# A change to a kernel

A Trainium2 kernel in raw Bass. Each change is traced through the code before it is run; then its result is given, and at the end why.

## The inputs

From the reference program:

~~~python
D_MODEL = 1024
BATCH = 1
SEQ = 512
DEPTH = 1
DEC_BATCH = 8
DEC_SEQ = 4
PAST_LEN = 4096
PAGE_SIZE = 128
MIX_W = D_MODEL
HEAD_DIM = 64
RET_HEADS = (MIX_W // 2) // HEAD_DIM
RET_W = RET_HEADS * HEAD_DIM
MOBA_HEADS = (MIX_W - RET_W) // HEAD_DIM
MOBA_W = MOBA_HEADS * HEAD_DIM
RET_CHUNK = 128
MOBA_BLOCK = 256
MOBA_TOPK = 3
MOBA_Q_CHUNK = 16
D_FF = -(-8 * D_MODEL // (3 * 256)) * 256
ROPE_BASE = 10000.0
NORM_EPS = 1e-6
IN_COLS = 4 * RET_W + 3 * MOBA_W
SPLITS = (RET_W, 2 * RET_W, 3 * RET_W, 4 * RET_W, 4 * RET_W + MOBA_W, 4 * RET_W + 2 * MOBA_W)
kernel_name = 'hybrid_retention_moba_adaln_step'
_drawn_inputs = setup_inputs
def setup_inputs(seed: int = 0) -> dict:
    key = jax.random.key(seed)
    ks = jax.random.split(key, 24)
    f32 = jnp.float32
    n_pages = PAST_LEN // PAGE_SIZE
    n_pool = (DEC_BATCH * n_pages * 5) // 4
    def nrm(k, shape, s):
        return jax.random.normal(k, shape, f32) * s
    page_table = jax.random.permutation(ks[6], n_pool)[:DEC_BATCH * n_pages].reshape(DEC_BATCH, n_pages).astype(jnp.int32)
    return {
        'x_prompt': nrm(ks[0], (BATCH, SEQ, D_MODEL), 1.0),
        'x_sample': nrm(ks[1], (DEC_BATCH, DEC_SEQ, D_MODEL), 1.0),
        'cache_k': nrm(ks[2], (DEPTH, n_pool, PAGE_SIZE, MOBA_HEADS, HEAD_DIM), 1.0),
        'cache_v': nrm(ks[3], (DEPTH, n_pool, PAGE_SIZE, MOBA_HEADS, HEAD_DIM), 1.0),
        'state_ret': nrm(ks[4], (DEPTH, DEC_BATCH, RET_HEADS, HEAD_DIM, HEAD_DIM), 0.3),
        'page_table': page_table,
        'c_prompt': nrm(ks[5], (BATCH, D_MODEL), 1.0),
        'c_sample': nrm(ks[7], (DEC_BATCH, D_MODEL), 1.0),
        'norm1_w': 1.0 + nrm(ks[8], (DEPTH, D_MODEL), 0.05),
        'norm2_w': 1.0 + nrm(ks[9], (DEPTH, D_MODEL), 0.05),
        'final_w': 1.0 + nrm(ks[10], (D_MODEL,), 0.05),
        'w_mod': nrm(ks[11], (DEPTH, D_MODEL, 6 * D_MODEL), 0.5 * D_MODEL ** -0.5),
        'b_mod': nrm(ks[12], (DEPTH, 6 * D_MODEL), 0.01),
        'w_in': nrm(ks[13], (DEPTH, D_MODEL, IN_COLS), D_MODEL ** -0.5),
        'ret_gn_w': 1.0 + nrm(ks[14], (DEPTH, RET_W), 0.05),
        'moba_norm_w': 1.0 + nrm(ks[15], (DEPTH, MOBA_W), 0.05),
        'w_out': nrm(ks[16], (DEPTH, MIX_W, D_MODEL), MIX_W ** -0.5),
        'w_gate': nrm(ks[17], (DEPTH, D_MODEL, D_FF), D_MODEL ** -0.5),
        'w_up': nrm(ks[18], (DEPTH, D_MODEL, D_FF), D_MODEL ** -0.5),
        'w_down': nrm(ks[19], (DEPTH, D_FF, D_MODEL), D_FF ** -0.5),
    }
def setup_inputs(seed=0):
    import zlib
    import numpy as np
    out = dict(_drawn_inputs(seed))
    spreads = {}
    factors = {'norm2_w': 3.696, 'ret_gn_w': 8.0, 'moba_norm_w': 5.166}
    for name, (base, spread) in spreads.items():
        noise = np.random.default_rng([zlib.crc32(name.encode()), seed]).standard_normal(out[name].shape)
        drawn = base * np.exp(spread * noise) if base else spread * noise
        out[name] = jnp.asarray(drawn.astype(out[name].dtype))
    for name, factor in factors.items():
        out[name] = (out[name] * factor).astype(out[name].dtype)
    return out
~~~

## The kernel

This version passes the check below. Parts that the changes do not touch are left out, as marked.

~~~python
from contextlib import ExitStack
import numpy as np
import concourse.bass as bass
from concourse import mybir
F32, F32R, I32 = mybir.dt.float32, mybir.dt.float32r, mybir.dt.int32
ALU, ACT, AX = mybir.AluOpType, mybir.ActivationFunctionType, mybir.AxisListType
P = 128
DM = 1024
T = 512
NB_SEQ, TS = 8, 4
S = NB_SEQ * TS
HD = 64
H = 8
HP = H // 2
W = H * HD
PAST, PAGE, BLOCK, TOPK = 4096, 128, 256, 3
NPAGE = PAST // PAGE
NBLK = PAST // BLOCK
GRP = 4
NGRP = NPAGE // GRP
ROWS = PAGE // 32
DFF = 2816
KT = DM // P
FT = DFF // P
TT = T // P
# ... lines 26 to 29 left out
CHUNK = 256
NIN = (4 * W + 3 * W) // CHUNK
NMOD = 6 * DM // CHUNK
# ... lines 33 to 98 left out
def decoder_step(nc, x_prompt, x_sample, cache_k, cache_v, state_ret, page_table, c_prompt, c_sample,
# ... lines 100 to 104 left out
    def sem(name):
        return persist.enter_context(nc.semaphore(name))
# ... lines 107 to 115 left out
    ident, ones = C("ident"), C("ones")
# ... lines 117 to 124 left out
    kidx = sb("kidx", [P, NB_SEQ * NGRP], I32)
    kix = [sb(f"kix{i}", [P, 1], I32) for i in range(4)]
# ... lines 127 to 148 left out
    zs = sb2("zs", [S, NIN * CHUNK])
# ... lines 150 to 154 left out
    zT = tmp("zT", [P, 28, T])
# ... lines 156 to 183 left out
    qbb = tmp("qbb", [P, W // 32, S])
    kbb = tmp("kbb", [P, W // 32, S])
# ... lines 186 to 188 left out
    qbd = [tmp(f"qbd{i}", [P, W // 32, 32]) for i in range(2)]
# ... lines 190 to 214 left out
    gmod2 = xs
    era4.close()
    era3.close()
    bank = [persist.enter_context(nc.psum_tensor(f"bank{i}", [P, 512], F32)) for i in range(8)]
# ... lines 219 to 221 left out
    s_w = [sem(f"w_loaded{i}") for i in range(2)]
# ... lines 223 to 228 left out
    s_mev, s_mtp, s_mp = sem("mod_copied+2"), sem("mod_turned+1"), sem("mod_pair_kept+1")
    s_silu, s_ctp, s_ct, s_vtp = sem("c_silu"), sem("c_turned"), sem("cT_ready"), sem("vec_turned")
    s_sqd, s_rin, s_xn, s_xsn = sem("squares"), sem("rms_inverse"), sem("x_normed"), sem("xs_normed")
    s_xt, s_stg, s_hhi, s_hlo = sem("act_turned"), sem("act_staged"), sem("act_hi"), sem("act_lo")
    s_xst, s_hs = sem("xs_turned"), sem("asT_ready")
    s_vt1, s_vt2 = sem("values_turned"), sem("values_copied")
# ... lines 235 to 241 left out
    s_kst, s_vst, s_sst = sem("k_prompt_stored"), sem("v_prompt_stored"), sem("ret_sample_stored")
    s_srot, s_sqt, s_sqe, s_sa = sem("s_rotated"), sem("s_qk_turned"), sem("s_qkT"), sem("s_scores")
    s_sad, s_so, s_soc, s_sot = sem("s_decayed"), sem("s_out"), sem("s_out_copied"), sem("s_out_turned")
    s_ssq, s_srs, s_srn, s_srt = sem("s_squares"), sem("s_rstd"), sem("s_normed"), sem("s_norm_turned")
# ... lines 246 to 252 stand in the diff
    s_gt, s_mx, s_mxt, s_rm = sem("gates"), sem("part_max"), sem("part_max_turned"), sem("row_max")
    s_mb, s_nb, s_ex, s_tp = sem("max_spread"), sem("exp_bias"), sem("exps"), sem("probs_turned")
    s_te, s_rsm, s_den, s_vd = sem("probsT_copied"), sem("part_den"), sem("denominators"), sem("page_used")
# ... lines 256 to 264 left out
    s_fh, s_fl = sem("ff_hi"), sem("ff_lo+1")
    s_spr = sem("s_ffn_product")
    s_ssl, s_smt, s_sme = sem("s_ffn_silu"), sem("s_ffn_turned"), sem("s_ffn_aT")
# ... lines 268 to 274 left out
    KD = (8, 8, 6)
    B_IN = NMA // 2
    B_MODB = B_IN + NIN // 2
    B_OUT = B_MODB + 1
    B_FFN = B_OUT + 2
    B_DOWN = B_FFN + FT // 2
    F_OUT, N_OUT = 2 * NIN, NIN
    F_FFN, N_FFN = F_OUT + 8, N_OUT + 4
    F_DOWN, N_DOWN = F_FFN + 2 * FT, N_FFN + FT
# ... lines 284 to 294 left out
        step(NB_SEQ, 0, head=False)
    block = persist.enter_context(nc.Block())
    @block.sync
    def _(sp):
        def store(dst, src):
            sp.dma_start(dst, src).then_inc(s_out, 16)
            N_STORES[0] += 1
        def chunk(u, view, at):
            sp.dma_start(raw[u][:, :, :], view[:, :, at]).then_inc(s_w[u], 16)
        sp.sem_inc(s_rs, 16)
# ... lines 305 to 323 left out
        def mod_beside(n):
            sp.dma_start(rawm[:, :, :], w_mod_v[:, :, bass.ds((NMA + n) * CHUNK, CHUNK)]).then_inc(s_wm, 16)
# ... lines 326 to 338 left out
        sp.wait_ge(s_vt2, 4)
        sp.dma_start(k_prompt[0, 0].rearrange("(i p) h d -> p i (h d)", p=P), scr[:, 0:4, :]).then_inc(s_kst, 16)
        sp.wait_ge(s_vt2, 8)
# ... lines 342 to 347 left out
        for s in range(8):
            r = sp.value_load(pt[0:1, s:s + 1], min_val=0, max_val=cv.shape[0] - 1)
            sp.dma_start(VB[s][:, :], cv[bass.ds(r, 1), :, :].rearrange("a p c -> (a p) c")).then_inc(s_v[s], 16)
        with sp.Fori(0, HP) as hp:
            sp.wait_ge(s_st, hp + 1)
            sp.dma_start(ret_prompt[0, 0].rearrange("h d v -> (h d) v")[bass.ds(hp * P, P), :], sst[:, 3, :]).then_inc(s_rs, 16)
# ... lines 354 to 356 left out
        sp.dma_start(ret_sample[0].rearrange("b (hp h2) d v -> (h2 d) b hp v", h2=2), state[:, :, :, :]).then_inc(s_sst, 16)
        with sp.Fori(1, NB_SEQ * NPAGE // 8) as i:
            for s in range(8):
                r = sp.value_load(pt[0:1, bass.ds(i * 8 + s, 1)], min_val=0, max_val=cv.shape[0] - 1)
                sp.wait_ge(s_vd, i * 8 + s - 7)
                sp.dma_start(VB[s][:, :], cv[bass.ds(r, 1), :, :].rearrange("a p c -> (a p) c")).then_inc(s_v[s], 16)
        for u in range(2):
            sp.wait_ge(s_lg, NGRP * NB_SEQ + 2)
            sp.wait_ge(s_md, NMOD - 1 + u)
            chunk(u, w_out_v, slice(u * CHUNK, (u + 1) * CHUNK))
        sp.wait_ge(s_vst, 16)
        sp.wait_ge(s_hlo, 2 * KT)
        sp.wait_ge(s_vd, NB_SEQ * NPAGE)
# ... lines 370 to 373 left out
        def ffn_chunk(u, at):
            sp.dma_start(raw[u][:, :, 0:P], w_gate_v[:, :, at]).then_inc(s_w[u], 16)
            sp.dma_start(raw[u][:, :, P:2 * P], w_up_v[:, :, at]).then_inc(s_w[u], 16)
# ... lines 377 to 384 left out
        for fb in range(DM // CHUNK):
            for n, kd in enumerate(KD):
                sp.wait_ge(s_ss, N_DOWN + c - 1)
                sp.dma_start(raw[c % 2][:, 0:kd, :], w_down_v[:, 8 * n:8 * n + kd, fb * CHUNK:(fb + 1) * CHUNK]).then_inc(s_w[c % 2], 16)
                c += 1
        sp.wait_ge(s_ft, F_DOWN + 24 + 2)
# ... lines 391 to 394 left out
        sp.wait_ge(s_y, TT + 1)
        store(y_sample.rearrange("b t d -> (b t) d"), x2s[:, :])
        for i in range(2):
            sp.wait_ge(s_ytok[i], 16 * TT // 2)
        sp.wait_ge(s_out, 16 * N_STORES[0])
    @block.gpsimd
    def _(pool):
        pool.wait_ge(s_idx, 1)
        pool.wait_ge(s_ss, NIN)
        ck = cache_k[0].rearrange("n (a r) h d -> (n a) (r h d)", r=ROWS)
        for u in range(4):
            pool.indirect_dma_start(Kb[u][:, :], None, ck, bass.IndirectOffsetOnAxis(kidx[:, u:u + 1], 0)).then_inc(s_k[u], 16)
        pool.wait_ge(s_sev, NIN + 2)
        pool.wait_ge(s_md, NMOD)
# ... lines 409 to 413 left out
        for n, dst in enumerate((qrs, krs)):
            z = zs[:, n * W:(n + 1) * W].rearrange("p (h c d) -> p h c d", h=H, c=2)
            o = dst[:, :].rearrange("p (h c d) -> p h c d", h=H, c=2)
            for half, op in enumerate((ALU.subtract, ALU.add)):
                pool.tensor_tensor(ta, z[:, :, half, :], cos, ALU.mult)
                pool.tensor_tensor(tb, z[:, :, 1 - half, :], sin, ALU.mult)
                pool.drain()
                pool.tensor_tensor(o[:, :, half, :], ta, tb, op)
                pool.drain()
        pool.sem_inc(s_srot, 1)
# ... lines 424 to 433 left out
        for b in range(2, NB_SEQ):
            masked_k(b)
# ... lines 436 to 443 stand in the diff
        for s in (s_p, s_pte):
            act.sem_inc(s, 1)
        act.sem_inc(s_le, 2)
        act.sem_inc(s_roc, 1)
# ... lines 448 to 450 left out
        for i in range(TT):
            act.activation(sq[:, :], xP[:, i, :], ACT.Square, accum_out=st[:, i:i + 1])
            act.drain()
# ... lines 454 to 458 left out
        act.drain()
        for i in range(TT):
# ... lines 461 to 464 left out
        def stage_hi(k, n):
            act.wait_ge(s_stg, n + 1)
            act.activation(ahi[:, k, :], stage[k % 2][:, :], ACT.Copy).then_inc(s_hhi, 1)
        def split_hi(m, q, kd=KT):
            act.wait_ge(s_ft, m + 1)
            act.activation(whi[q % 2][:, 0:kd, :], raw[q // 2][:, 0:kd, q % 2 * P:(q % 2 + 1) * P], ACT.Copy).then_inc(s_hi, 1)
        act.wait_ge(s_w[0], 16 * (B_IN + 1))
        split_hi(0, 0)
        for k in range(KT):
            act.wait_ge(s_xt, k + 1)
            if k >= 2:
                act.wait_ge(s_hlo, k - 1)
# ... lines 477 to 483 stand in the diff
                        n = (q + 1) % 4
# ... lines 485 to 490 stand in the diff
                body(0, False)
            with act.Fori(int(peel), pairs - 1) as i:
                body(i, False)
            body(pairs - 1, True)
        def evict_z(i, q):
            act.wait_ge(s_ft, 4 * i + q + 3)
            act.activation(zT[:, bass.ds(4 * i + q, 1), :].rearrange("p a t -> p (a t)"), bank[q % 2][:, :], ACT.Copy).then_inc(s_ev, 1)
        stage_pairs(0, B_IN, NIN // 2, lambda i: 16 * (B_IN + i + 1), evict_z)
        act.wait_ge(s_sev, NIN + 2)
        act.activation(zs[:, 3 * W:4 * W], zs[:, 3 * W:4 * W], ACT.Silu).then_inc(s_ssg, 1)
        with act.Fori(0, HP) as hp:
            act.wait_ge(s_ro, hp + 2)
            for h2 in range(2):
                act.activation(rettok[:, :, bass.ds(hp * P + h2 * HD, HD)],
# ... lines 505 to 507 left out
        def copy_qk(hp):
            act.activation(scr[:, 3, :], zT[:, bass.ds(MK + hp, 1), :].rearrange("p a t -> p (a t)"), ACT.Copy)
            act.activation(scr[:, 0, :], zT[:, bass.ds(MQ + hp, 1), :].rearrange("p a t -> p (a t)"), ACT.Copy).then_inc(s_qk, 1)
# ... lines 511 to 521 left out
        def keep_logits(b, e):
            act.wait_ge(s_lg, NGRP * b + 4 * e + 6)
            act.activation(lgs[:, 4 * e:4 * e + 4, :], bank[e][:, :].rearrange("p (g c) -> p g c", g=4), ACT.Copy).then_inc(s_le, 1)
        def exps(b):
            act.wait_ge(s_nb, b + 1)
            for g in range(NGRP):
# ... lines 528 to 538 left out
        def step(b, par, head=True, tail=True, rest=True):
            for slot in range(8):
                if head:
                    (probs if slot % 2 == 0 else probs_t)(b, slot // 2)
                if tail and slot == 2:
                    exps(b - 1)
# ... lines 545 to 550 stand in the diff
                if isinstance(b, int) and b == NB_SEQ - 1:
# ... lines 552 to 558 stand in the diff
        act.activation(sq_ret, rettok, ACT.Square)
        act.wait_ge(s_on, 4 * H + 1)
        act.activation(sq_moba, mobatok, ACT.Square).then_inc(s_hsq, 1)
        act.activation(zT[:, RG:RG + 4, :], zT[:, RG:RG + 4, :], ACT.Silu).then_inc(s_sg, 1)
        act.wait_ge(s_hri, 1)
# ... lines 564 to 573 stand in the diff
        for k in range(KT):
            act.wait_ge(s_xt, 2 * KT + k + 1)
            act.activation(x2T[:, k, :], bank[2 + k % 2][:, :], ACT.Copy).then_inc(s_xr, 1)
        for f in range(KT):
            if f + 2 < KT:
                if f % 2 == 0:
                    act.wait_ge(s_w[(f + 2) // 2 % 2], 16 * (B_OUT + (f + 2) // 4 + 1))
                split_hi(F_OUT + f + 2, (f + 2) % 4)
            act.wait_ge(s_ev, F_OUT + f + 3)
# ... lines 583 to 585 left out
        act.wait_ge(s_w[0], 16 * (B_FFN + 2))
        split_hi(F_FFN, 0)
# ... lines 588 to 593 left out
        act.drain()
        act.activation(xsn2[:, :], x2s[:, :], ACT.Copy, scale=st2[0:S, 1:2]).then_inc(s_x2n, 1)
        for k in range(KT):
            act.wait_ge(s_nx, k + 1)
            act.activation(stage[k % 2][:, :], stage[k % 2][:, :], ACT.Identity,
                           scale=gain[:, k, NB_SEQ:NSEQ], bias=mT[:, 24 + k, NB_SEQ:NSEQ]).then_inc(s_stg, 1)
            stage_hi(k, 2 * KT + k)
        def sample_silu(n):
            act.wait_ge(s_sev, N_FFN + n + 3)
            act.activation(xtmp[:, 0:P], xtmp[:, 0:P], ACT.Silu).then_inc(s_ssl, 1)
        def evict_ffn(i, q):
            act.wait_ge(s_ft, F_FFN + 4 * i + q + 3)
            if q % 2 == 0:
                act.wait_ge(s_fl, 2 * i + q // 2 + 1)
                act.activation(stage[0][:, :], bank[0][:, :], ACT.Silu).then_inc(s_ev, 1)
                if not (isinstance(i, int) and i + q == 0):
                    sample_silu(2 * i + q // 2 - 1)
# ... lines 611 to 624 stand in the diff
            if i < TT:
                act.wait_ge(s_yt, i + 1)
            else:
                act.wait_ge(s_x3, 1)
            y = ytok[i % 2][0:n, :] if i < TT else x2s[:, :]
            if i >= 2 and i < TT:
                act.wait_ge(s_ytok[i % 2], 16)
            if i < TT:
# ... lines 633 to 635 left out
            else:
                act.activation(gmod2[:, :], x2s[:, :], ACT.Square, accum_out=st[0:n, 0:1])
            act.drain().then_inc(s_ysq, 1)
# ... lines 639 to 641 left out
    def _(pe):
        for s in (s_ft, s_lg):
            pe.sem_inc(s, 2)
        for s in (s_ptp, s_pv, s_mtp, s_ro):
            pe.sem_inc(s, 1)
# ... lines 647 to 652 left out
        pe.transpose(bank[5][:, 0:NVEC], vrow[:, :], ident[0:NVEC, 0:NVEC]).then_inc(s_vtp, 1)
# ... lines 654 to 663 left out
        def turn_mod(pair):
            pe.wait_ge(s_mp, pair + 1)
            pe.wait_ge(s_mev, 2 * pair + 4)
            for f in range(4):
                last = pe.transpose(bank[3][:, f * P:(f + 1) * P], mst[:, f * P:(f + 1) * P], ident)
            last.then_inc(s_mtp, 1)
        with pe.Fori(0, NMA // 2) as i:
            for u in range(2):
                pe.wait_ge(s_w[u], 16 * (i + 1))
                mod_chunk(raw[u], i, u)
            turn_mod(i)
        pe.wait_ge(s_mp, NMA // 2 + 1)
# ... lines 676 to 681 left out
        for k in range(KT):
            if k >= 2:
                pe.wait_ge(s_stg, k - 1)
# ... lines 685 to 689 left out
        def tile(m, q, kd=KT, hi=None, lo=None, k0=0, out=None, first=True, final=True, ready=None):
            hi, lo = (ahi, alo) if hi is None else (hi, lo)
            out = bank[q % 2] if out is None else out
            pe.wait_ge(s_lo, m + 1)
            for k in range(kd):
                if ready is not None:
                    pe.wait_ge(s_hlo, ready + k + 1)
                pe.matmul(out[:, :], whi[q % 2][:, k, :], hi[:, k0 + k, :], start=(first and k == 0), stop=False)
                pe.matmul(out[:, :], whi[q % 2][:, k, :], lo[:, k0 + k, :], start=False, stop=False)
                last = pe.matmul(out[:, :], wlo[q % 2][:, k, :], hi[:, k0 + k, :], start=False, stop=(final and k == kd - 1))
            last.then_inc(s_ft, 1)
        def sample_chunk(u, lhs, kd=KT, first=True, final=True, out=None):
            rows_by_k(bank[4 + u] if out is None else out, lhs, raw[u], kd, first, final).then_inc(s_ss, 1)
        def stage_pair(F, N, i, after=None, ready=None, sample_ready=None):
            for q in range(4):
                pe.wait_ge(s_ev, F + 4 * i + q + 1)
                tile(F + 4 * i + q, q, ready=ready if q == 0 else None)
# ... lines 707 to 713 left out
        def mod_between(i, q):
# ... lines 715 to 717 left out
            elif q == 0 and not isinstance(i, int):
                turn_mod(NMA // 2 + i - 1)
        stage_pair(0, 0, 0, mod_between, ready=0, sample_ready=1)
        with pe.Fori(1, NIN // 2) as i:
            stage_pair(0, 0, i, mod_between)
        turn_mod(NMOD // 2 - 2)
# ... lines 724 to 731 stand in the diff
            for j in range(4):
# ... lines 733 to 742 stand in the diff
                          start=True, stop=True).then_inc(s_rr, 1)
        def retention(hp, last_pair):
            pe.wait_ge(s_rk, 2 * hp + 1)
            for c in range(TT):
                last = pe.transpose(bank[2][:, c * P:(c + 1) * P], scr[:, 1, c * P:(c + 1) * P], ident)
            last.then_inc(s_kt1, 1)
            pe.wait_ge(s_rk, 2 * hp + 2)
            for h2 in range(2):
                r = 64 * h2
                for c in range(TT):
# ... lines 753 to 758 left out
            for c in range(TT):
                last = pe.matmul(bank[3][:, c * P:(c + 1) * P], scr[:, 4, c * P:(c + 1) * P],
                                 rvtok[:, c, bass.ds(hp * P, P)], start=True, stop=True)
# ... lines 762 to 841 left out
        def keys(b, par, g):
            if g % 4 == 0:
                pe.wait_ge(s_le, 2 * b + g // 4 + 1)
            pe.wait_ge(s_kt, NGRP * b + g + 1)
# ... lines 846 to 858 left out
        def weigh_pages(b, g):
            for pg in range(GRP):
                s = (4 * g + pg) % 8
                pe.wait_ge(s_v[s], 16 * (4 * b + (4 * g + pg) // 8 + 1))
                pe.matmul(bank[4][32 * pg:32 * pg + 32, :], pT[:, g, 32 * pg:32 * pg + 32],
                          VB[s][:, :], start=(g == 0), stop=(g == NGRP - 1)).then_inc(s_vd, 1)
# ... lines 865 to 871 left out
        def fold(b):
            pe.wait_ge(s_of, b + 1)
            pe.matmul(bank[3][0:32, 128:128 + HD], C("sum_pv"), sm[:, 832:896], start=True, stop=True).then_inc(s_oe, 1)
        def step(b, par, head=True, tail=True, rest=True):
            pair = b // 2 if isinstance(b, int) else (b - par) // 2
            prev = b - 1
            if head:
                pe.wait_ge(s_qd, b + 1)
                pe.wait_ge(s_qk, pair + 1)
            for slot in range(8):
# ... lines 882 to 894 left out
                if tail and slot == 2:
                    pe.wait_ge(s_mx, prev + 1)
                    pe.transpose(bank[3][0:1, 0:P], sm[:, 56:57], ident).then_inc(s_mxt, 1)
# ... lines 898 to 908 left out
                if tail and slot == 4:
                    pe.transpose(bank[3][0:S, 0:P], sm[:, 576:608], ident).then_inc(s_tt, 1)
# ... lines 911 to 919 left out
                if tail and slot == 5:
                    pe.matmul(bank[4][0:32, :], sm[0:S, 704:736], zs[:, 6 * W:7 * W], start=False, stop=False)
                if rest and slot == 6:
                    if tail:
                        pe.wait_ge(s_rcp, prev + 1)
                    fold(b - 2)
            if head:
                weigh(b, pair, par, 3)
# ... lines 928 to 931 left out
        for k in range(KT):
            src = rettok if k < 4 else mobatok
            if k >= 2:
                pe.wait_ge(s_stg, KT + k - 1)
# ... lines 936 to 946 stand in the diff
        last.then_inc(s_oft, 1)
        pe.wait_ge(s_x2l, 16)
# ... lines 949 to 952 left out
        def gates_to_rows(n):
            pe.wait_ge(s_hs, 2 + 2 * n)
            for k in range(KT):
                last = pe.transpose(bank[6 + k // 4][0:S, (k % 4) * P:(k % 4 + 1) * P], asm[:, k * S:(k + 1) * S], ident)
            last.then_inc(s_gmt, 1)
        gates_to_rows(0)
# ... lines 959 to 963 left out
        for f in range(1, KT):
            if f >= 2:
                pe.wait_ge(s_ev, F_OUT + f + 1)
                tile(F_OUT + f, f % 4)
# ... lines 968 to 974 left out
        for k in range(KT):
            last = pe.transpose(bank[7][:, k * S:(k + 1) * S], xsn2[:, k * P:(k + 1) * P], ident[0:S, 0:S])
        last.then_inc(s_xst, 1)
        def turn_ff(n):
            pe.wait_ge(s_spr, n + 1)
            pe.transpose(bank[7][:, 0:P], asm[:, 0:P], ident).then_inc(s_smt, 1)
        def turn_before(i, q):
            if q % 2 and not (isinstance(i, int) and i + q == 1):
                turn_ff(2 * i + q // 2 - 1)
# ... lines 984 to 1002 stand in the diff
        for i in range(TT):
            if i >= 2:
                pe.wait_ge(s_y, i - 1)
            for k in range(KT):
                last = pe.transpose(bank[2 * (i % 2) + k // 4][:, (k % 4) * P:(k % 4 + 1) * P], x2T[:, k, i * P:(i + 1) * P], ident)
            last.then_inc(s_yt, 1)
    @block.vector
    def _(dve):
        tt, ts, cp = dve.tensor_tensor, dve.tensor_scalar, dve.tensor_copy
        for s in (s_ev, s_sev, s_mev):
            dve.sem_inc(s, 2)
        for s in (s_fl, s_mp, s_on):
            dve.sem_inc(s, 1)
        dve.memset(cT[:, :, :], 0.0)
        dve.memset(mst[:, :], 0.0)
        dve.drain()
        def then(ins):
            dve.drain()
            return ins
        dve.wait_ge(s_ctp, 1)
        cp(cT[:, :, 0:NSEQ], bank[4][:, 0:KT * NSEQ].rearrange("p (k s) -> p k s", k=KT)).then_inc(s_ct, 1)
# ... lines 1024 to 1030 left out
        def keep_mod(pair, e):
            dve.wait_ge(s_md, 2 * pair + e + 1)
            fold_groups(mst[0:32, CHUNK * e:CHUNK * (e + 1)], bank[6 + e], s_mev)
        def modulation(pair):
            dve.wait_ge(s_mtp, pair + 2)
            f = bass.ds(4 * pair, 4)
            then(tt(mT[:, f, :], bank[3][:, :].rearrange("p (f s) -> p f s", f=4)[:, :, 0:NSEQ],
                    vT[:, f].unsqueeze(2).broadcast_to((P, 4, NSEQ)), ALU.add)).then_inc(s_mp, 1)
        def gains(f0, v0):
            dve.scalar_tensor_tensor(gain[:, :, :], mT[:, f0:f0 + KT, :], 1.0,
                                     vT[:, v0:v0 + KT].unsqueeze(2).broadcast_to((P, KT, NSEQ)), ALU.add, ALU.mult)
            dve.drain().then_inc(s_mt, 1)
        for pair in range(NMA // 2):
# ... lines 1044 to 1046 left out
            if pair == 0:
# ... lines 1048 to 1052 left out
                dve.drain().then_inc(s_rin, 1)
        dve.drain()
        gains(8, V_N1)
        def act_lo(k, n):
            dve.wait_ge(s_hhi, n + 1)
            tt(alo[:, k, :], stage[k % 2][:, :], ahi[:, k, :].bitcast(F32), ALU.subtract).then_inc(s_hlo, 1)
        def split_lo(m, q, kd=KT):
            dve.wait_ge(s_hi, m + 1)
            tt(wlo[q % 2][:, 0:kd, :], raw[q // 2][:, 0:kd, q % 2 * P:(q % 2 + 1) * P],
               whi[q % 2][:, 0:kd, :].bitcast(F32), ALU.subtract).then_inc(s_lo, 1)
        split_lo(0, 0)
        for k in range(KT):
            act_lo(k, k)
        def by_seq(x):
            return x.unsqueeze(3).broadcast_to((P, KT, NB_SEQ, TS))
        asT4 = asT[:, :, :].rearrange("p k (b t) -> p k b t", t=TS)
        def sample_h(n, f_shift):
            dve.wait_ge(s_xst, n)
            then(tt(asT4, bank[7][:, 0:KT * S].rearrange("p (k b t) -> p k b t", k=KT, t=TS), by_seq(gain[:, :, 0:NB_SEQ]), ALU.mult))
            tt(asT4, asT4, by_seq(mT[:, f_shift:f_shift + KT, 0:NB_SEQ]), ALU.add).then_inc(s_hs, 1)
        sample_h(1, 0)
        dve.wait_ge(s_pt, 16)
        dve.wait_ge(s_const, 16)
        for g in range(GRP):
# ... lines 1077 to 1087 stand in the diff
                        sample(i, q // 2)
            if peel:
                body(0, False)
            with dve.Fori(int(peel), pairs - 1) as i:
                body(i, False)
            body(pairs - 1, True)
        def sample_z(i, u):
            dve.wait_ge(s_ss, 2 * i + u + 1)
            fold_groups(zs[:, bass.ds((2 * i + u) * CHUNK, CHUNK)], bank[4 + u], s_sev)
            keep_mod(NMA // 2 + i, u)
        def mod_pair_before(i, q):
            if q == 0 and not (isinstance(i, int) and i == 0):
# ... lines 1100 to 1114 stand in the diff
            for n, sec in enumerate((RK, RQ)):
                dve.wait_ge(s_rr, 2 * hp + n + 1)
                tt(scr[:, 3, :], zT[:, bass.ds(sec + hp, 1), :].rearrange("p a t -> p (a t)"), C("cos"), ALU.mult)
                then(tt(stage[0][:, :], bank[n][:, :], C("sin"), ALU.mult))
                then(tt(scr[:, 1 - n, :], scr[:, 3, :], stage[0][:, :], ALU.add))
                dve.drain().then_inc(s_rk, 1)
            dve.wait_ge(s_kt1, hp + 1)
            tt(scr[:, 4, :].rearrange("p (c h d) -> p c h d", c=4, h=2), bank[2][:, :].rearrange("p (c h d) -> p c h d", c=4, h=2),
               C("k_dec")[:, bass.ds(2 * hp, 2)].unsqueeze(1).unsqueeze(3).broadcast_to((P, 4, 2, HD)), ALU.mult).then_inc(s_kt2, 1)
            dve.wait_ge(s_ra, hp + 1)
            dve.wait_ge(s_ro, hp + 1)
            for h2 in range(2):
                tt(scr[:, 5 + h2, :].rearrange("p (c i) -> p c i", c=4), bank[4 + h2][:, :].rearrange("p (c i) -> p c i", c=4),
                   dec3[:, bass.ds(2 * hp + h2, 1), :].broadcast_to((P, 4, P)), ALU.mult)
            tt(scr[:, 2, :].rearrange("p (c i) -> p c i", c=4), scr[:, 0, :].rearrange("p (c i) -> p c i", c=4),
               C("q_dec")[:, bass.ds(hp, 1), :].broadcast_to((P, 4, P)), ALU.mult).then_inc(s_rad, 1)
            dve.wait_ge(s_kv, hp + 1)
            dve.wait_ge(s_rs, 16 * hp + 16)
            for c in range(TT):
# ... lines 1134 to 1141 left out
                if c < TT - 1:
                    dve.drain()
                else:
                    dve.drain().then_inc(s_st, 1)
# ... lines 1146 to 1149 left out
        cp(sT[:, 0, :, :], bank[2][:, 0:P].rearrange("p (h s) -> p h s", h=HP))
        then(cp(sT[:, 1, :, :], bank[2][:, P:2 * P].rearrange("p (h s) -> p h s", h=HP)))
# ... lines 1152 to 1157 left out
        last.then_inc(s_sad, 1)
        dve.wait_ge(s_so, 1)
        for h2 in range(2):
# ... lines 1161 to 1166 stand in the diff
        k3 = qrs[:, :].rearrange("p (h d) -> p h d", h=H)
        sp3 = lambda x: x.unsqueeze(2).broadcast_to((S, H, HD))
        then(dve.tensor_reduce(st[0:S, 0:H], bank[0][0:S, :].rearrange("p (h d) -> p h d", h=H), AX.X, ALU.add))
# ... lines 1170 to 1177 left out
        tt(ret_s[:, :], ret_s[:, :], zs[:, 3 * W:4 * W], ALU.mult).then_inc(s_srn, 1)
# ... lines 1179 to 1195 left out
        def norm(b, pair, par, u):
            dve.wait_ge(s_pv, 4 * b + u + 2)
            then(dve.reciprocal(st2[:, 24 + u % 2:25 + u % 2], st[:, 16 + u:17 + u]))
            then(ts(mobatok[:, u, bass.ds(pair * P + par * HD, HD)], bank[7][:, 0:HD],
# ... lines 1200 to 1215 stand in the diff
            dve.tensor_reduce(sm[:, 8:8 + NGRP], lgs[:, :, :], AX.X, ALU.max)
            dve.wait_ge(s_own, b + 1)
            tt(sm[:, 512:544], bank[3][:, 64:64 + S], C("own_mask")[:, bass.ds(b, 1), :].rearrange("p a s -> p (a s)"), ALU.add)
            dve.drain().then_inc(s_s1, 1)
        def select(b):
            dve.wait_ge(s_gt, b + 1)
            cp(sm[:, 16:32].rearrange("p (g e) -> p e g", e=2), bank[3][:, 0:16].rearrange("p (e g) -> p e g", e=2))
            then(cp(sm[:, 32:40], bank[3][:, 16:24]))
            gall = sm[:, 16:32].unsqueeze(1).broadcast_to((P, NGRP, NBLK))
            gown = sm[:, 32:40].unsqueeze(2).broadcast_to((P, NGRP, NBLK))
            gt = sm[:, 64:192].rearrange("p (n m) -> p n m", n=NGRP)
            eq = sm[:, 192:320].rearrange("p (n m) -> p n m", n=NGRP)
# ... lines 1228 to 1246 left out
        def denominators(b):
# ... lines 1248 to 1250 left out
            cp(by_page(sm[0:S, 704:832]), turned(bank[3][0:S, 0:P])).then_inc(s_to, 1)
        def fold_heads(b):
            dve.wait_ge(s_vd, NPAGE * (b + 1))
            then(tt(od[:, :, :], bank[4][:, :].rearrange("p (h d) -> p h d", h=H),
                    C("head_diag").unsqueeze(2).broadcast_to((P, H, HD)), ALU.mult))
            then(dve.tensor_reduce(sm[:, 832:896], od[:, :, :].rearrange("p h d -> p d h"), AX.X, ALU.add)).then_inc(s_of, 1)
        def keep_out(b, par):
            dve.wait_ge(s_oe, b + 1)
            then(ts(oall[:, bass.ds(b, 1), :].rearrange("p a d -> p (a d)"), bank[3][0:32, 128:128 + HD],
                    sm[0:32, 940 + par:941 + par], None, ALU.mult)).then_inc(s_oa, 1)
# ... lines 1261 to 1269 left out
        def step(b, par, head=True, tail=True, rest=True):
# ... lines 1271 to 1273 left out
            for slot in range(8):
# ... lines 1275 to 1287 left out
                elif slot > 1 and head:
                    norm(b, pair, par, slot // 2 - 1)
                elif slot == 1 and not first and (head or tail):
                    norm(prev, (prev - (1 - par)) // 2, 1 - par, 3)
# ... lines 1292 to 1295 left out
                if rest and slot == 4:
                    fold_heads(b - 2)
                if tail and slot == 4:
                    denominators(prev)
                if tail and slot == 5:
                    dve.wait_ge(s_den, prev + 1)
# ... lines 1302 to 1313 stand in the diff
        dve.drain()
        dve.tensor_reduce(s1, heads(sq_ret), AX.X, ALU.add)
        then(dve.tensor_reduce(s2, heads(sq_moba), AX.X, ALU.add))
        both = gain[:, :, 0:8]
# ... lines 1318 to 1323 left out
        for k in range(KT):
            dve.wait_ge(s_xt, KT + k + 1)
            if k < 4:
                dve.scalar_tensor_tensor(stage[k % 2][:, :], bank[k % 2][:, :], vT[:, V_GN + k:V_GN + k + 1],
                                         zT[:, RG + k, :], ALU.mult, ALU.mult).then_inc(s_stg, 1)
            else:
# ... lines 1330 to 1339 stand in the diff
        then(dve.tensor_reduce(st[0:32, 0:8], o2, AX.X, ALU.add))
        then(ts(st2[0:32, 8:16], st[0:32, 0:8], 1.0 / HD, EPS, ALU.mult, ALU.add))
# ... lines 1342 to 1345 left out
        for h2 in range(2):
            for hp in range(HP):
                ob = bank[5][0:HD, 0:256].rearrange("p (b h t) -> p h b t", b=NB_SEQ, t=TS)[:, 2 * hp + h2]
                cp(asT[64 * h2:64 * h2 + 64, 4 + hp, :].rearrange("p (b t) -> p b t", t=TS), ob)
        dve.drain()
        tt(asT[:, 4:8, :], asT[:, 4:8, :], vT[:, V_MN:V_MN + 4].unsqueeze(2).broadcast_to((P, HP, S)), ALU.mult)
        dve.drain().then_inc(s_oas, 1)
        asm4 = asm[:, 0:256].rearrange("p (k b t) -> p k b t", k=KT, t=TS)
        def gates(f0, n, dst):
            cp(asm4, by_seq(mT[:, f0:f0 + KT, 0:NB_SEQ]))
            dve.drain().then_inc(s_hs, 1)
            dve.wait_ge(s_gmt, n + 1)
            for e in range(2):
                cp(dst[:, e * 512:(e + 1) * 512], bank[6 + e][0:S, :])
            dve.drain()
# ... lines 1361 to 1365 left out
        def evict_out(i, q):
            f = 4 * i + q
            dve.wait_ge(s_ft, F_OUT + f + 3)
# ... lines 1369 to 1383 left out
        dve.drain().then_inc(s_x2s, 1)
# ... lines 1385 to 1393 left out
        for k in range(KT):
            tt(stage[k % 2][:, :], x2T[:, k, :], rb[:, :], ALU.mult).then_inc(s_nx, 1)
            if k >= 1:
                act_lo(k - 1, 2 * KT + k - 1)
                dve.drain()
        act_lo(KT - 1, 3 * KT - 1)
        sample_h(2, 24)
        def evict_ffn(i, q):
            n = 2 * i + q // 2
            if q % 2 == 0 and not (isinstance(n, int) and n == 0):
                sample_product(n - 1)
            if q % 2:
                dve.wait_ge(s_ft, F_FFN + 4 * i + q + 3)
                dve.wait_ge(s_ev, F_FFN + 4 * i + q + 2)
                tt(stage[1][:, :], stage[0][:, :], bank[1][:, :], ALU.mult).then_inc(s_ev, 1)
                dve.wait_ge(s_fh, n + 1)
                tt(flo[:, bass.ds(n, 1), :].rearrange("p a t -> p (a t)"), stage[1][:, :],
                   fhi[:, bass.ds(n, 1), :].rearrange("p a t -> p (a t)").bitcast(F32), ALU.subtract)
                dve.drain().then_inc(s_fl, 1)
        def sample_ffn(i, u):
# ... lines 1414 to 1416 left out
            if not (isinstance(n, int) and n == 0):
                keep_turned(n - 1)
        def sample_product(n):
            dve.wait_ge(s_ssl, n + 1)
            then(tt(asm[0:S, 0:P], xtmp[:, 0:P], xtmp[:, P:2 * P], ALU.mult)).then_inc(s_spr, 1)
        def keep_turned(n):
# ... lines 1423 to 1432 stand in the diff
        def sample_down(fb):
            dve.wait_ge(s_ss, N_DOWN + 3 * fb + 3)
            sample_rows(fb * CHUNK, bank[4 + fb % 2], gmod2, x2s)
        c = 0
# ... lines 1437 to 1445 stand in the diff
        for half in range(2):
            evict_down(DM // CHUNK - 1, half)
        sample_down(DM // CHUNK - 1)
        dve.drain().then_inc(s_x3, 1)
        dve.wait_ge(s_fw, 16)
        for i in range(TT + 1):
            n = P if i < TT else S
            dve.wait_ge(s_ysq, i + 1)
            if i < TT:
# ... lines 1455 to 1460 left out
            for e in range(2):
                c = slice(512 * e, 512 * e + 512)
                if i < TT:
# ... lines 1464 to 1466 left out
            dve.drain().then_inc(s_y, 1)
# ... lines 1468 to 1489 left out
~~~

## The check

Each version is built for the chip and then run in the instruction-level simulator with its race detector on. The run must end, and the outputs must be finite and agree with the reference within bounds. A version can fail by a data race, a semaphore race, a deadlock, NaN or inf, wrong values, a read of memory that it has not written, or a refusal by the build. The simulator fills memory that was never written with NaN and refuses most reads of bytes that still belong to an earlier tile.

## Change 1, to the kernel above

~~~diff
--- before.py
+++ after.py
@@ -246,7 +246,7 @@
     s_sas, s_ssg = sem("s_ret_mixed"), sem("s_gate_silu")
     s_sdc = sem("s_state_decayed")
     s_km, s_kvs, s_sts = sem("s_kmask"), sem("s_kv"), sem("s_state_new")
-    s_idx, s_qd = sem("page_rows"), sem("qbd_ready")
+    s_idx, s_qd, s_ask = sem("page_rows"), sem("qbd_ready"), sem("k_asked")
     s_k = [sem(f"k_loaded{i}") for i in range(4)]
     s_v = [sem(f"v_loaded{i}") for i in range(8)]
     s_kt, s_lg, s_own, s_s1 = sem("k_turned"), sem("logits+2"), sem("own_logits"), sem("block_sums")
@@ -436,8 +436,7 @@
         with pool.Fori(1, NB_SEQ * NGRP // 4) as i:
             for u in range(4):
                 pool.wait_ge(s_kt, 4 * i + u - 3)
-                pool.tensor_copy(kix[u][:, :], kidx[:, bass.ds(4 * i + u, 1)])
-                pool.drain()
+                pool.sem_inc(s_ask, 1)
                 pool.indirect_dma_start(Kb[u][:, :], None, ck, bass.IndirectOffsetOnAxis(kix[u][:, :], 0)).then_inc(s_k[u], 16)
     @block.scalar
     def _(act):
@@ -477,7 +476,7 @@
             act.activation(stage[k % 2][:, :], bank[2 + k % 2][:, :], ACT.Identity,
                            scale=gain[:, k, NB_SEQ:NSEQ], bias=mT[:, k, NB_SEQ:NSEQ]).then_inc(s_stg, 1)
             stage_hi(k, k)
-        def stage_pairs(F, B, pairs, loads, evict, peel=False):
+        def stage_pairs(F, B, pairs, loads, evict, peel=False, split_next=None):
             def body(i, last):
                 for q in range(4):
                     if not (last and q == 3):
@@ -485,6 +484,8 @@
                         if n % 2 == 0:
                             act.wait_ge(s_w[n // 2], loads(i + (n == 0)))
                         split_hi(F + 4 * i + q + 1, n)
+                    elif split_next:
+                        split_next()
                     if evict:
                         evict(i, q)
             if peel:
@@ -545,6 +546,8 @@
                 if tail and slot in (3, 4):
                     keep_probs(b - 1, slot - 3)
                 if head and slot in (3, 7):
+                    if isinstance(b, int) and b == 0 and slot == 3:
+                        act.wait_ge(s_sst, 16)
                     keep_logits(b, slot // 4)
             if head and par == 1:
                 act.wait_ge(s_sc, 4 * b + 4)
@@ -552,7 +555,6 @@
                     return
                 copy_qk(b // 2 + 1 if isinstance(b, int) else (b - 1) // 2 + 1)
         act.wait_ge(s_ro, HP + 1)
-        act.wait_ge(s_sst, 16)
         copy_qk(0)
         moba_steps(act, step)
         act.wait_ge(s_hn, 1)
@@ -564,10 +566,11 @@
         act.activation(gain[:, :, 0:8].rearrange("p a b -> p a b"), gain[:, :, 0:8], ACT.Sqrt).then_inc(s_hrs, 1)
         for k in range(KT):
             stage_hi(k, KT + k)
-        act.wait_ge(s_vd, NB_SEQ * NPAGE)
-        act.wait_ge(s_w[0], 16 * (B_OUT + 1))
-        for q in range(2):
-            split_hi(F_OUT + q, q)
+            if k == 3:
+                act.wait_ge(s_vd, NB_SEQ * NPAGE)
+                act.wait_ge(s_w[0], 16 * (B_OUT + 1))
+            if k in (3, 4):
+                split_hi(F_OUT + k - 3, k - 3)
         act.wait_ge(s_ofs, 1)
         act.activation(st2[0:32, 0:8], st2[0:32, 8:16], ACT.Sqrt).then_inc(s_ofq, 1)
         act.wait_ge(s_oas, 1)
@@ -611,14 +614,19 @@
             else:
                 act.wait_ge(s_ev, F_FFN + 4 * i + q + 3)
                 act.activation(fhi[:, bass.ds(2 * i + q // 2, 1), :].rearrange("p a t -> p (a t)"), stage[1][:, :], ACT.Copy).then_inc(s_fh, 1)
-        stage_pairs(F_FFN, B_FFN, FT // 2, lambda i: 16 * (B_FFN + 2 * i + 2), evict_ffn, peel=True)
-        sample_silu(FT - 1)
+        def split_down(c, half, kd):
+            act.wait_ge(s_w[c % 2], 16 * (B_FFN + FT + c // 2 + 1))
+            split_hi(F_DOWN + 2 * c + half, 2 * (c % 2) + half, kd)
+        stage_pairs(F_FFN, B_FFN, FT // 2, lambda i: 16 * (B_FFN + 2 * i + 2), evict_ffn, peel=True,
+                    split_next=lambda: split_down(0, 0, KD[0]))
         c = 0
         for fb in range(DM // CHUNK):
             for n, kd in enumerate(KD):
-                act.wait_ge(s_w[c % 2], 16 * (B_FFN + FT + c // 2 + 1))
                 for half in range(2):
-                    split_hi(F_DOWN + 2 * c + half, 2 * (c % 2) + half, kd)
+                    if c or half:
+                        split_down(c, half, kd)
+                if c == 0:
+                    sample_silu(FT - 1)
                 c += 1
         for i in range(TT + 1):
             n = P if i < TT else S
@@ -724,8 +732,6 @@
         for u in range(2):
             pe.wait_ge(s_w[u], 16 * (B_MODB + 1))
             mod_chunk(raw[u], NMOD // 2 - 1, u)
-        turn_mod(NMOD // 2 - 1)
-        pe.wait_ge(s_mp, NMOD // 2 + 1)
         pe.wait_ge(s_ev, 2 * NIN + 2)
         n = 0
         for sec in (MK, MV, RV):
@@ -733,10 +739,12 @@
                 if n >= 2:
                     pe.wait_ge(s_vt2, n - 1)
                 for i in range(TT):
-                    last = pe.transpose(bank[2 + n % 2][:, i * P:(i + 1) * P], zT[:, sec + j, i * P:(i + 1) * P], ident)
+                    last = pe.transpose(bank[n % 2][:, i * P:(i + 1) * P], zT[:, sec + j, i * P:(i + 1) * P], ident)
                 last.then_inc(s_vt1, 1)
                 n += 1
         pe.wait_ge(s_vt2, 12)
+        turn_mod(NMOD // 2 - 1)
+        pe.wait_ge(s_mp, NMOD // 2 + 1)
         def rotate(hp):
             for n, sec in enumerate((RK, RQ)):
                 pe.matmul(bank[n][:, :], C("rot"), zT[:, bass.ds(sec + hp, 1), :].rearrange("p a t -> p (a t)"),
@@ -936,11 +944,12 @@
             turn_rows(lambda i: src[:, i, (k % 4) * P:(k % 4 + 1) * P], k, KT + k, bank[k % 2])
             if k < 3:
                 weigh_pages(NB_SEQ - 1, 5 + k)
-        fold(NB_SEQ - 1)
-        pe.wait_ge(s_hlo, 2 * KT)
+            if k == 5:
+                fold(NB_SEQ - 1)
         for q in range(2):
             pe.wait_ge(s_ev, F_OUT + q + 1)
-            tile(F_OUT + q, q)
+            pe.wait_ge(s_stg, 2 * KT - 1 + q)
+            tile(F_OUT + q, q, ready=KT if q == 0 else None)
         pe.wait_ge(s_ofr, 1)
         for b in range(NB_SEQ):
             last = pe.transpose(bank[5][0:HD, b * 32:(b + 1) * 32], oall[:, b, :], ident[0:32, 0:32])
@@ -984,19 +993,20 @@
         stage_pair(F_FFN, N_FFN, 0, turn_before, ready=2 * KT, sample_ready=3)
         with pe.Fori(1, FT // 2) as i:
             stage_pair(F_FFN, N_FFN, i, turn_before)
-        turn_ff(FT - 1)
-        gates_to_rows(1)
-        pe.wait_ge(s_fl, FT + 1)
-        pe.wait_ge(s_sme, FT)
         c = 0
         for fb in range(DM // CHUNK):
             for n, kd in enumerate(KD):
+                pe.wait_ge(s_fl, 8 * n + kd + 1)
                 for half in range(2):
+                    if c == 0 and half == 1:
+                        turn_ff(FT - 1)
+                        gates_to_rows(1)
                     if n == 0 and fb != 1:
                         pe.wait_ge(s_ev, F_DOWN + half + (2 * fb - 1 if fb else 1))
                     tile(F_DOWN + 2 * c + half, half, kd, fhi, flo, 8 * n, bank[2 * (fb % 2) + half], n == 0, n == 2)
                 if n == 0:
                     pe.wait_ge(s_sev, N_DOWN + fb + 1)
+                pe.wait_ge(s_sme, 8 * n + kd)
                 sample_chunk(c % 2, lambda k: aT[:, 8 * n + k, :], kd, n == 0, n == 2, bank[4 + fb % 2])
                 c += 1
         pe.wait_ge(s_ev, F_DOWN + 8 + 2)
@@ -1077,11 +1087,13 @@
             q = slice(32 * g, 32 * g + 32)
             last = ts(kidx[q, :], pt[q, :].rearrange("p (n g) -> p n g", g=GRP)[:, :, g], 32.0, C("row32")[q, :], ALU.mult, ALU.add)
         last.then_inc(s_idx, 1)
-        def stage_pairs(F, pairs, evict, sample, peel=False):
+        def stage_pairs(F, pairs, evict, sample, peel=False, split_next=None):
             def body(i, last):
                 for q in range(4):
                     if not (last and q == 3):
                         split_lo(F + 4 * i + q + 1, (q + 1) % 4)
+                    elif split_next:
+                        split_next()
                     if evict:
                         evict(i, q)
                     if q % 2:
@@ -1100,15 +1112,15 @@
                 modulation(NMA // 2 + i - 1)
         stage_pairs(0, NIN // 2, mod_pair_before, sample_z, peel=True)
         modulation(NMOD // 2 - 2)
-        for e in range(2):
-            keep_mod(NMOD // 2 - 1, e)
-        modulation(NMOD // 2 - 1)
         n = 0
         for dst in (scr, mvtok, rvtok):
             for j in range(4):
                 dve.wait_ge(s_vt1, n + 1)
-                cp(dst[:, 0:4, j * P:(j + 1) * P], bank[2 + n % 2][:, :].rearrange("p (i f) -> p i f", i=TT)).then_inc(s_vt2, 1)
+                cp(dst[:, 0:4, j * P:(j + 1) * P], bank[n % 2][:, :].rearrange("p (i f) -> p i f", i=TT)).then_inc(s_vt2, 1)
                 n += 1
+        for e in range(2):
+            keep_mod(NMOD // 2 - 1, e)
+        modulation(NMOD // 2 - 1)
         dec3 = C("decay")
         dve.wait_ge(s_kst, 16)
         def retention(hp, last_pair):
@@ -1161,6 +1173,20 @@
             r = 64 * h2
             last = cp(sT[r:r + 64, 0, :, :], bank[6 + h2][r:r + 64, 0:P].rearrange("p (h s) -> p h s", h=HP))
         last.then_inc(s_soc, 1)
+        def block_diagonal(b, par):
+            qv = qbd[par][:, :, :].rearrange("p (g hh half) c -> p g hh half c", g=4, hh=2)
+            qi = qbb[0:32, :, :].rearrange("p (g hh half) s -> p g hh half s", g=4, hh=2)
+            for pg in range(GRP):
+                for hh in range(2):
+                    cp(qv[32 * pg:32 * pg + 32, :, hh, :, hh * 16 + pg * 4:hh * 16 + pg * 4 + 4],
+                       qi[:, :, hh, :, bass.ds(TS * b, TS)])
+            dve.drain().then_inc(s_qd, 1)
+        dve.transpose(qbb[0:32, :, :], zs[:, 4 * W:5 * W])
+        dve.transpose(kbb[0:32, :, :], zs[:, 5 * W:6 * W])
+        for x in qbd:
+            dve.memset(x[:, :, :], 0.0)
+        dve.drain()
+        block_diagonal(0, 0)
         dve.wait_ge(s_sot, 1)
         dve.wait_ge(s_ssg, 1)
         r3 = ret_s[:, :].rearrange("p (h d) -> p h d", h=H)
@@ -1200,16 +1226,11 @@
                     st2[:, 24 + u % 2:25 + u % 2], None, ALU.mult)).then_inc(s_on, 1)
         def turn_keys(b, g):
             dve.wait_ge(s_k[g % 4], 16 * (2 * b + g // 4 + 1))
+            following = NGRP * b + g + 4
+            if not (isinstance(following, int) and following >= NB_SEQ * NGRP):
+                cp(kix[g % 4][:, :], kidx[:, bass.ds(following, 1)])
             dve.wait_ge(s_lg, NGRP * b + g + 1)
             dve.transpose(KTb[g % 2][:, :, :, :], Kb[g % 4][:, :]).then_inc(s_kt, 1)
-        def block_diagonal(b, par):
-            qv = qbd[par][:, :, :].rearrange("p (g hh half) c -> p g hh half c", g=4, hh=2)
-            qi = qbb[0:32, :, :].rearrange("p (g hh half) s -> p g hh half s", g=4, hh=2)
-            for pg in range(GRP):
-                for hh in range(2):
-                    cp(qv[32 * pg:32 * pg + 32, :, hh, :, hh * 16 + pg * 4:hh * 16 + pg * 4 + 4],
-                       qi[:, :, hh, :, bass.ds(TS * b, TS)])
-            dve.drain().then_inc(s_qd, 1)
         def block_sums(b):
             dve.wait_ge(s_le, 2 * b + 4)
             dve.tensor_reduce(sm[:, 0:NGRP], lgs[:, :, :], AX.X, ALU.add)
@@ -1302,12 +1323,6 @@
                     then(dve.reciprocal(sm[0:32, 941 - par:942 - par], bank[3][0:32, 0:1])).then_inc(s_rcp, 1)
                 if rest and slot == 6:
                     keep_out(b - 2, par)
-        dve.transpose(qbb[0:32, :, :], zs[:, 4 * W:5 * W])
-        dve.transpose(kbb[0:32, :, :], zs[:, 5 * W:6 * W])
-        for x in qbd:
-            dve.memset(x[:, :, :], 0.0)
-        dve.drain()
-        block_diagonal(0, 0)
         turn_keys(0, 0)
         moba_steps(dve, step)
         dve.wait_ge(s_hsq, 1)
@@ -1330,10 +1345,11 @@
                 ts(stage[k % 2][:, :], bank[k % 2][:, :], vT[:, V_MN + k - 4:V_MN + k - 3], None, ALU.mult).then_inc(s_stg, 1)
             act_lo(k, KT + k)
             dve.drain()
-        fold_heads(NB_SEQ - 1)
+            if k == 3:
+                fold_heads(NB_SEQ - 1)
+            if k in (4, 5):
+                split_lo(F_OUT + k - 4, k - 4)
         keep_out(NB_SEQ - 1, 1)
-        for q in range(2):
-            split_lo(F_OUT + q, q)
         dve.drain()
         o2 = sm[0:32, 0:512].rearrange("p (b d) -> p b d", b=NB_SEQ)
         then(tt(o2, oall[:, :, :], oall[:, :, :], ALU.mult))
@@ -1423,10 +1439,8 @@
             dve.wait_ge(s_smt, n + 1)
             cp(aT[:, bass.ds(n, 1), :].rearrange("p a s -> p (a s)"), bank[7][:, 0:S])
             dve.drain().then_inc(s_sme, 1)
-        stage_pairs(F_FFN, FT // 2, evict_ffn, sample_ffn, peel=True)
-        sample_product(FT - 1)
-        keep_turned(FT - 1)
-        gates(40, 1, gmod2)
+        stage_pairs(F_FFN, FT // 2, evict_ffn, sample_ffn, peel=True,
+                    split_next=lambda: split_lo(F_DOWN, 0, KD[0]))
         def evict_down(fb, half):
             dve.wait_ge(s_ft, F_DOWN + 6 * fb + 4 + half + 3)
             residual(2 * fb + half, 40 + 2 * fb + half, bank[2 * (fb % 2) + half])
@@ -1437,9 +1451,14 @@
         for fb in range(DM // CHUNK):
             for n, kd in enumerate(KD):
                 for half in range(2):
-                    split_lo(F_DOWN + 2 * c + half, 2 * (c % 2) + half, kd)
+                    if c or half:
+                        split_lo(F_DOWN + 2 * c + half, 2 * (c % 2) + half, kd)
                     if n == 0 and fb:
                         evict_down(fb - 1, half)
+                if c == 0:
+                    sample_product(FT - 1)
+                    keep_turned(FT - 1)
+                    gates(40, 1, gmod2)
                 c += 1
                 if n == 0 and fb:
                     sample_down(fb - 1)
~~~

### Trace

**1. The hunks in order.**
- New semaphore `s_ask`.
- Pool's copy into `kix` and its drain give way to `pool.sem_inc(s_ask, 1)`.
- ScalarE and VectorE `stage_pairs` gain `split_next`.
- The `s_sst` wait moves from before `copy_qk(0)` to before `keep_logits(0, 0)`.
- ScalarE puts `split_hi(F_OUT + q)` at k = 3, 4, with the `s_vd` and `s_w[0]` waits at k = 3.
- ScalarE's first down split moves into the last FFN trip, and `sample_silu(FT - 1)` follows chunk 0.
- PE value transposes move to banks 0/1, ahead of `turn_mod(11)`.
- PE `fold(7)` moves to k = 5, and the out tiles wait on `s_stg` and per-k `s_hlo`.
- PE down: `s_fl` and `s_sme` are awaited per chunk, with the last `turn_ff` and `gates_to_rows(1)` before half 1.
- VectorE mirrors these, moves `qbb`, `kbb`, `qbd` earlier, and writes `kix` in `turn_keys`.

**2. Page index handoff.** Does each gather see its own `kix`? `turn_keys(b, g)` copies column 8b+g+4 into `kix[g % 4]`, then the transpose increments `s_kt`. Pool's gather j = 4i+u waits for `s_kt >= j - 3`, so transpose j-4, behind the copy of column j, has finished. First trip j = 4: needs 1, set by g = 0, which copied column 4. Middle j = 30: needs 27, and transpose 26 copied column 30. Last j = 63: needs 60, and transpose 59 copied 63. VectorE is strict FIFO and the transpose's increment comes after the copy. The `following >= 64` guard drops columns 64 to 67 when `b` is a plain integer. The step driver is left out; the integer tests for `NB_SEQ - 1` in ScalarE's step fit a peeled last sequence.

**3. Overwriting `kix`.** Can the copy hit an index still being read? Before it stands `dve.wait_ge(s_k[g % 4], 16 * (2 * b + g // 4 + 1))`. For j = 8, slot 0, that is 48: three gathers, the third being the one that read column 8. The DMA page of the Trainium skill states that only the full count means the data has landed, so those indices are spent. Gathers 0 to 3 read `kidx` directly. Row numbers are at most about 320·32 = 10240, below the 2^24 limit of VectorE's fp32 path. `s_ask` has no printed waiter, so it orders nothing and nothing depends on it.

**4. Value transposes in banks 0/1.** `pe.wait_ge(s_ev, 2 * NIN + 2)` is 30: seed 2 plus 28 evictions, so both banks are empty. For n >= 2 the wait `s_vt2 >= n - 1` frees bank n % 2. `rotate` writes banks 0/1 only after `s_vt2 >= 12`.

**5. The moved modulation pair.** `turn_mod(11)` waits `s_mp >= 12` (seed 1 + 11) and `s_mev >= 26` (seed 2 + 24). VectorE has finished `modulation(10)`, then 12 copies, then both `keep_mod`; PE never waits on those before its own 12 transposes. `modulation(11)` needs `s_mtp >= 13`, supplied by that turn. Bank 3 is therefore read before retention uses it, by `pe.wait_ge(s_mp, NMOD // 2 + 1)`. Could a load reuse `mst` after `s_vt2`? SP lines 342 to 347 are left out; no printed line shows it.

**6. `qbb`, `kbb`, `qbd` earlier.** Their source `zs[:, 4W:6W]` was folded by VectorE itself, and the Silu touches only `3W:4W`. `block_diagonal` is defined before use and gives one `s_qd`, which PE's step 0 awaits as 1. Whether these tiles overlay sample temporaries depends on allocations left out, as does what the `s_sst` wait protects. The old order shows no VectorE `s_sst` wait before these writes; ScalarE keeps it before the first `lgs` write.

**7. Output projection start.** Is there a cycle through k = 3? PE issues `weigh_pages` at k = 0..2, so `s_vd` reaches 256 before k = 3 is turned. ScalarE waits for it after `stage_hi(3)`, and VectorE's `fold_heads(7)` waits for the same count after `act_lo(3)`. PE's k = 5 turn needs `s_stg >= 12`, met by k = 3; `fold` then needs `s_of = 8`, given right after. VectorE k = 4 needs `stage_hi(4)`, which follows `split_hi(28)`, whose needs (`s_ft >= 29`, `w_out`) are already under way. No engine waits backward.

**8. The out tiles.** Bank 0 last held k = 6 and bank 1 k = 7; `s_stg >= 15` and `16` are exactly those reads. `ready=KT` makes matmul k wait for `s_hlo >= 9 + k`, and each `act_lo` itself waited for `ahi`. Tile 1 follows tile 0, which has already seen `s_hlo` 16. `fold(7)` writes bank 3 after `s_of`, which VectorE gives after its earlier bank 3 reads.

**9. First down split.** F_DOWN = 28 + 8 + 44 = 80. `split_hi(80, 0)` waits `s_ft >= 81`, so tile 78, last reader of `whi[0]`, is done. SP's load waits `s_ss >= 39`, the sample chunk of the last pair's q = 0, 1, issued before tile 79. VectorE's `split_lo(80)` waits only for that split. ScalarE then copies `fhi[21]`, which VectorE awaits afterwards by `s_fh`. No cycle.

**10. Down opening.** PE c = 0 needs `s_fl >= 9` (seed 1 + 8), `s_ev >= 81` and `s_lo >= 81`. Before half 1, `turn_ff(21)` needs `s_spr >= 22`: VectorE gives it after `split_lo(81)`, which needs `split_hi(81)` at `s_ft >= 82`, already met by tile 79. `sample_silu(21)` comes right after that split and before ScalarE's c = 1 wait for tile 80. `keep_turned(21)` then awaits `s_smt`, and `gates` overwrites `asm` only after it, raising `s_hs` to 4 for `gates_to_rows(1)`. VectorE's wait `s_gmt >= 2` follows. The last chunk asks for `s_fl >= 23` and `s_sme >= 22`, both final values.

**11. Weighing.** No fault follows from the printed lines. The riskiest new access is the gather's read of VectorE-written `kix`, closed by `pool.wait_ge(s_kt, 4 * i + u - 3)` one way and the `s_k` wait the other. What remains is hidden overlays under the earlier `qbd` group, the late `mst` and the moved `s_sst` wait. The forecast is a pass.

Verdict before the run: it passes the check (chance of passing: 75 in 100).

### Result

The version passed the check.

## Why change 1 passed

A near version failed with a data race:

~~~text
PsumBankConflict: PSUM bank conflict (core 0): DVE READ(bank0) and the earlier PE WRITE(bank0) both use PSUM bank 0, partitions 0-31, and nothing orders them: the earlier instruction is PE instruction #3150 and engine DVE is only synchronized with PE instructions through #3141.
Prior Instruction I-4431 :  PE Matmult out=[dt.float32@bank0_set:[[512, 128], [1, 512]]] in=[dt.float32r@alo_set+512:[[4096, 128], [1, 512]], dt.float32r@whi0_set+128:[[1024, 128], [1, 128]]] start_tensor_calc=False stop_tensor_calc=False tile_size=(128, 128) tile_position=(0, 0) 
[cut]
~~~

From that version to this one (the hunks that bear on the fault; 11 others are left out):

~~~diff
--- before.py
+++ after.py
@@ -943,4 +949,5 @@
         for q in range(2):
             pe.wait_ge(s_ev, F_OUT + q + 1)
+            pe.wait_ge(s_stg, 2 * KT - 1 + q)
             tile(F_OUT + q, q, ready=KT if q == 0 else None)
         pe.wait_ge(s_ofr, 1)
~~~

The weakest place is the start of the output projection, where `tile(F_OUT + q, q, ...)` reuses banks 0 and 1 while VectorE may still be reading the turned activations. With `ready=KT`, matmul k waits only for `s_hlo >= 9 + k`, so k = 0 and 1 need 9 and 10, met by `act_lo` of k = 0 and 1. `s_ev` is already 30. `s_lo >= 29` comes after VectorE's k = 4. None of these covers its read of k = 6 from bank 0.

The line `pe.wait_ge(s_stg, 2 * KT - 1 + q)` asks for 15 and 16, which are the increments made by the reads of k = 6 and k = 7.

The near version lacks that line. Its message names the PE writer: `alo` +512, `whi0` +128, bank 0, `start_tensor_calc=False`, the hi·lo matmul of k = 1. The read is likely that of k = 6: after its last transpose as #3141 come four transposes for k = 7, three matmuls for k = 0 and two for k = 1, ending at #3150. The kernel before the change was protected by `pe.wait_ge(s_hlo, 2 * KT)`, the removed line. The rule comes from the message: unordered accesses by two engines to one bank and partitions conflict. The Trainium skill's PSUM page says the same.

The trace in hindsight. Step 8 decided it: "`s_stg >= 15` and `16` are exactly those reads" recounts correctly as 8 + 7 and 8 + 8, and names the line the near version lacked. Step 2 leaned on strict FIFO for the copy into `kix` being finished by the transpose's increment; the run's acceptance does not settle the chip. Steps 5 and 6 left open the `mst` reload, the overlays under `qbd` and the moved `s_sst` wait. They rested on left-out lines; the simulator run raised no fault there. Step 2 also assumed a peeled last sequence in the unprinted step driver.

To carry over. When one full-count wait is split into per-tile waits so that matmuls start early, check that some remaining wait still covers the last read of the PSUM bank those matmuls overwrite, as well as the readiness of their operands.
